# A change to a kernel

A Trainium2 kernel in Tile. Each change is traced through the code before it is run; then its result is given, and at the end why.

## The inputs

From the reference program:

~~~python
D_MODEL = 1024
BATCH = 1
SEQ = 1024
DEPTH = 2
CTX_LEN = 256
GRID_W = 64
N_EVEN = (DEPTH + 1) // 2
N_ODD = DEPTH // 2
NORM_EPS = 1e-6
F32 = jnp.float32
LRU_WIDTH = D_MODEL
LRU_HEADS = 8
LRU_HEAD_DIM = LRU_WIDTH // LRU_HEADS
LRU_CONV = 4
LRU_C = 8.0
S5_WIDTH = D_MODEL // 2
S5_GROUP = 16
S5_GROUPS = S5_WIDTH // S5_GROUP
S5_STATE = 64
S5_DT_MIN = 1e-3
S5_DT_MAX = 1e-1
EVEN_SPLITS = (LRU_WIDTH, 2 * LRU_WIDTH, 2 * LRU_WIDTH + S5_WIDTH)
EVEN_IN = 2 * LRU_WIDTH + 2 * S5_WIDTH
EVEN_MIX = LRU_WIDTH + S5_WIDTH
MLA_HEADS = 8
MLA_Q_RANK = 384
MLA_KV_RANK = 256
MLA_NOPE = 128
MLA_ROPE = 64
MLA_V = 128
MLA_WIDTH = MLA_HEADS * MLA_V
MLA_SPLITS = (MLA_Q_RANK, MLA_Q_RANK + MLA_KV_RANK, MLA_Q_RANK + MLA_KV_RANK + MLA_ROPE)
MLA_IN = MLA_Q_RANK + MLA_KV_RANK + MLA_ROPE + MLA_WIDTH
MLA_SCALE = 1.0 / math.sqrt(MLA_NOPE + MLA_ROPE)
ROPE_AXIS = MLA_ROPE // 2
ROPE_BASE = 10000.0
Q_BLOCK = 128
kernel_name = 'hybrid_rglru_s5_mla_prefix_dit'
~~~

The reference program's inputs, by name, type and shape:

~~~text
x: float32 [1, 1024, 1024]
c: float32 [1, 1024]
ctx: float32 [1, 256, 1024]
c_ctx: float32 [1024]
norm_g: float32 [2, 1024]
mod_w: float32 [2, 1024, 3072]
mod_b: float32 [2, 3072]
ev_w_in: float32 [1, 1024, 3072]
lru_conv_w: float32 [1, 4, 1024]
lru_conv_b: float32 [1, 1024]
lru_wr: float32 [1, 2, 8, 128, 128]
lru_br: float32 [1, 2, 1024]
lru_wi: float32 [1, 2, 8, 128, 128]
lru_bi: float32 [1, 2, 1024]
lru_lam: float32 [1, 2, 1024]
s5_lam_re: float32 [1, 2, 32, 64]
s5_lam_im: float32 [1, 2, 32, 64]
s5_log_dt: float32 [1, 2, 32, 64]
s5_b_re: float32 [1, 2, 32, 64, 16]
s5_b_im: float32 [1, 2, 32, 64, 16]
s5_c_re: float32 [1, 2, 32, 16, 64]
s5_c_im: float32 [1, 2, 32, 16, 64]
s5_d: float32 [1, 32, 16]
s5_glu_w: float32 [1, 512, 512]
s5_glu_b: float32 [1, 512]
ev_w_out: float32 [1, 1536, 1024]
mla_w_in: float32 [1, 1024, 1728]
mla_q_norm: float32 [1, 384]
mla_w_uq: float32 [1, 384, 1536]
mla_kv_norm: float32 [1, 256]
mla_w_ukv: float32 [1, 256, 2048]
mla_w_out: float32 [1, 1024, 1024]
final_g: float32 [1024]
~~~

## The kernel

This version passes the check below. Parts that the changes do not touch are left out, as marked.

~~~python
import math
from contextlib import ExitStack
import numpy as np
import concourse.bass as bass
import concourse.tile as tile
from concourse import mybir
F32 = mybir.dt.float32
F32R = mybir.dt.float32r
AF = mybir.ActivationFunctionType
ALU = mybir.AluOpType
PSUM = bass.MemoryType.PSUM
DRAM = bass.MemoryType.DRAM
NCTX, NLAT, NT = 256, 1024, 1280
BLK = ((0, 256), (256, 512), (768, 512))
SEG = ((0, 256, 1), (256, 1024, 0))
CH, NCH = 8, 160
EXT = NCH + 32
MAGIC = 1.5 * 2.0 ** 23
TWO_PI = float(np.float32(6.283185))
ONE_PI = TWO_PI / 2
# ... lines 21 to 26 left out
def shape_constants():
# ... lines 28 to 35 left out
    kpow = np.stack([ang, mag], 1).astype(np.float32)
    c = np.arange(NCH)[None, :]
    tau = np.where(d == 0, c, np.where(c < 32, 31 - c, 191 - c)).astype(np.float32)
    dmask = np.zeros((4, 2, 16, 16), np.float32)
# ... lines 40 to 42 left out
    row = (t // 64).astype(np.float32)[:, None] * inv
# ... lines 44 to 50 left out
    return {
        "ident": ident, "sel": np.tile(np.eye(32, 2, dtype=np.float32), (4, 1)), "kpow": kpow, "tau": tau,
# ... lines 53 to 117 left out
class Kernel:
    def __init__(self, ctx, tc, t):
        self.tc, self.nc, self.t = tc, tc.nc, t
        self.const = ctx.enter_context(tc.tile_pool(name="const", bufs=1))
        self.dram = ctx.enter_context(tc.tile_pool(name="dram", bufs=1, space=DRAM))
# ... lines 123 to 126 left out
    def pool(self, name, side="left"):
        return self.tc.alloc_tile_pool(name=name, bufs=1, side=side, reuse_waits="tile")
    def tl(self, pool, shape, tag, bufs, dtype=F32):
        self.n += 1
        return pool.tile(shape, dtype, name=f"{tag}_{self.n}", tag=tag, bufs=bufs)
    def big(self, shape=(128, NT), dtype=F32, name="b"):
        self.n += 1
        return self.slots.tile(list(shape), dtype, name=f"{name}_{self.n}", tag="big", bufs=11)
    def far(self, shape=(128, NT), dtype=F32, name="f"):
        self.n += 1
        return self.rslots.tile(list(shape), dtype, name=f"{name}_{self.n}", tag="far", bufs=16)
# ... lines 138 to 141 left out
        return self.extra.tile(list(shape), dtype, name=f"{name}_{self.n}", tag="more", bufs=7)
    def bslot(self, shape=(128, NT), dtype=F32, name="s"):
        self.n += 1
        return self.bp.tile(list(shape), dtype, name=f"{name}_{self.n}", tag="b", bufs=8)
    def bank(self, shape, tag, bufs):
        n = math.prod(shape[1:])
        p = self.tl(self.ps, [128, 512], tag, bufs)[:, 0:n]
        if len(shape) == 2:
            return p
        names = "abc"[:len(shape) - 1]
        return p.rearrange(f"p ({' '.join(names)}) -> p {' '.join(names)}", **dict(zip(names, shape[1:])))
    def split(self, raw, pool, tag, bufs, shape):
        nc = self.nc
        self.n += 1
        hi = pool.tile(shape, F32R, name=f"{tag}_hi_{self.n}", tag=tag + "h", bufs=bufs)
        nc.scalar.copy(hi, raw)
        lo = pool.tile(shape, F32R, name=f"{tag}_lo_{self.n}", tag=tag + "l", bufs=bufs)
        nc.vector.tensor_sub(lo, raw, hi.bitcast(F32))
        return hi, lo
    def weights(self, src, k, n=128):
        return self.weight_parts(self.raw_weights(src, k, n))
    def raw_weights(self, src, k, n=128):
        self.n += 1
        raw = self.wp.tile([128, k, n], F32, name=f"wraw_{self.n}", tag="wraw", bufs=1)
        self.nc.sync.dma_start(raw, src)
        return raw
    def weight_parts(self, raw):
        return self.split(raw, self.wp, "w", 2, list(raw.shape))
# ... lines 170 to 173 left out
    def mm3(self, out, w, x, start, stop):
        mm = self.nc.tensor.matmul
        mm(out, w[0], x[0], start=start, stop=False)
        mm(out, w[0], x[1], start=False, stop=False)
        mm(out, w[1], x[0], start=False, stop=stop)
# ... lines 179 to 184 left out
    def load_const(self, *names):
        nc, t = self.nc, self.t
        for name in names:
            a = self.const.tile(list(t[name].shape), F32, name=f"c_{name}", tag=f"c_{name}")
            nc.sync.dma_start(a, t[name])
            setattr(self, name, a)
    def set_const(self):
        nc, c = self.nc, self.const
        self.ones = c.tile([128, 128], F32, name="ones")
        nc.vector.memset(self.ones, 1.0)
        self.ones_r = c.tile([128, 128], F32R, name="ones_r")
        nc.vector.tensor_copy(self.ones_r, self.ones)
        self.eps = c.tile([128, 1], F32, name="eps")
        nc.vector.memset(self.eps, EPS)
        self.anew = c.tile([128, EXT], F32, name="anew")
        nc.vector.memset(self.anew, 1.0)
        nc.vector.memset(self.anew[0:64, 0:1], 0.0)
        nc.vector.memset(self.anew[64:128, EXT - 1:EXT], 0.0)
        self.half_pi = c.tile([128, 1], F32, name="half_pi")
        nc.vector.memset(self.half_pi, math.pi / 2)
        self.cs = c.tile([128, 8, 32], F32, name="cs")
        nc.vector.memset(self.cs, 0.0)
        nc.scalar.activation(self.cs[:, :, 0:2], self.cT, AF.Silu)
        self.gneg = c.tile([128, 29], F32, name="gneg")
        nc.vector.tensor_scalar(self.gneg, self.gains[:, 0:29], -1.0, None, ALU.mult)
        self.mod = {}
        for layer, part in ((0, 0), (0, 1), (0, 2), (1, 0), (1, 1), (1, 2)):
            self.mod[layer, part] = c.tile([128, 2, 8], F32, name=f"mod{layer}{part}")
    def mod_load(self, runs, alloc):
        nc, t = self.nc, self.t
        tiles = []
        for j in range(4):
            m = alloc([128, 2, 512], name="mw")
            c0 = 0
            for layer, part, k0, nk in runs:
                a = part * 1024 + 128 * k0
                nc.sync.dma_start(m[:, :, c0:c0 + 128 * nk],
                                  t["mod_w"][layer, 256 * j:256 * j + 256, a:a + 128 * nk].rearrange("(a p) c -> p a c", a=2))
                c0 += 128 * nk
            tiles.append(m)
        return tiles
    def mod_unit(self, *a):
        for _ in self.mod_steps(*a):
            pass
    def mod_steps(self, runs, tiles, alloc, tag="s5", bufs=2):
        nc = self.nc
        pm = self.bank([128, 512], tag, bufs)
        for kt in range(8):
            g = 32 * (kt % 4)
            nc.tensor.matmul(pm[g:g + 32, :], self.cs[:, kt, :], tiles[kt // 2][:, kt % 2], start=(kt < 4), stop=(kt >= 4))
        row = alloc([128, 512], name="mrow")
        nc.vector.tensor_copy(row, pm)
        yield
        pt = self.bank([128, 4, 2], tag, bufs)
        for cc in range(4):
            nc.tensor.matmul(pt[:, cc], row[:, 128 * cc:128 * cc + 128], self.sel, start=True, stop=True)
        c0 = 0
        for layer, part, k0, nk in runs:
            for i in range(2):
                nc.vector.tensor_add(self.mod[layer, part][:, i, k0:k0 + nk], pt[:, c0:c0 + nk, i],
                                     self.mod_b[:, layer, part, k0:k0 + nk])
            c0 += nk
    def norm_scale(self, layer, k0, nk):
        sc = self.mod[layer, 1]
        g = self.gneg[:, 8 * layer + k0:8 * layer + k0 + nk]
        for i in range(2):
            self.nc.vector.scalar_tensor_tensor(sc[:, i, k0:k0 + nk], sc[:, i, k0:k0 + nk], 1.0, g, ALU.add, ALU.mult)
    def neg_rstd(self, banks, r, n):
        nc = self.nc
        for ps, s, z in banks:
            nc.scalar.activation(r[:, s:s + z], ps, AF.Ln, bias=self.eps, scale=1.0 / n)
        for ps, s, z in banks:
            e = r[:, s:s + z]
            t = self.row((128, z))
            nc.scalar.activation(e, e, AF.Exp, scale=-0.5)
            nc.scalar.activation(t, e, AF.Square, scale=math.sqrt(0.5 / n))
            nc.vector.scalar_tensor_tensor(t, ps, n * EPS, t, ALU.add, ALU.mult)
            nc.vector.scalar_tensor_tensor(e, t, -1.5, e, ALU.add, ALU.mult)
        return r
    def column_sums(self, acc, n=NT, tag="g", bufs=3):
        blocks = BLK if n == NT else [(s, min(512, n - s)) for s in range(0, n, 512)]
        banks = []
        for s, z in blocks:
            p = self.bank([128, z], tag, bufs)
            self.nc.tensor.matmul(p, self.ones, acc[:, s:s + z], start=True, stop=True)
            banks.append((p, s, z))
        return banks
    def token_rstd(self, accs, n, chans, tag="g", bufs=3):
        nc = self.nc
        nb = n // 128
        ps = self.bank([128, nb], tag, bufs)
        for j in range(nb):
            for i, acc in enumerate(accs):
                nc.tensor.matmul(ps[:, j:j + 1], acc[:, 128 * j:128 * j + 128], self.ones[:, 0:1],
                                 start=i == 0, stop=i == len(accs) - 1)
        return self.rstd_of(ps, chans), n
    def rstd_of(self, ps, chans):
        nc = self.nc
        nb = ps.shape[1]
        m = self.tl(self.const, [128, 3, 10], "rstd", 2)
        e, t, h = (m[:, i, 0:nb] for i in range(3))
        nc.scalar.activation(e, ps, AF.Sqrt, bias=self.eps, scale=1.0 / chans)
        nc.vector.tensor_scalar(h, ps, 0.5 / chans, 0.5 * EPS, ALU.mult, ALU.add)
        nc.vector.reciprocal(e, e)
        nc.vector.tensor_mul(t, e, e)
        nc.vector.tensor_mul(t, t, h)
        nc.vector.scalar_tensor_tensor(e, t, -1.5, e, ALU.add, ALU.mult)
        return e
    def spread(self, rstd, tag="g", bufs=3):
        e, n = rstd
        banks = []
        for s, z in BLK if n == NT else [(s, min(512, n - s)) for s in range(0, n, 512)]:
            p = self.bank([128, z], tag, bufs)
            for a in range(0, z, 128):
                j = (s + a) // 128
                self.nc.tensor.matmul(p[:, a:a + 128], e[:, j:j + 1].to_broadcast([128, 128]), self.ident, start=True, stop=True)
            banks.append((p, s, z))
        return banks
# ... lines 303 to 319 stand in the diff
        ts(n_, th, INV_2PI, MAGIC, ALU.mult, ALU.add)
        ts(n_, n_, -MAGIC, None, ALU.add)
        stt(u, n_, -C1, th, ALU.mult, ALU.add)
        stt(u, n_, -C2, u, ALU.mult, ALU.add)
        stt(u, n_, -C3, u, ALU.mult, ALU.add)
        ts(u, u, INV_2PI, None, ALU.mult)
# ... lines 326 to 352 stand in the diff
        nc.vector.reciprocal(den, den)
# ... lines 354 to 364 stand in the diff
        nc.vector.memset(bb[:, :, 32], 0.0)
        vx = lambda *shape: self.tl(sp, [128, *shape], "vx", 4)
        b_r, b_i = vx(32, 16), vx(32, 16)
        for k, b in enumerate((b_r, b_i)):
            nc.sync.dma_start(b, t["s5bc"][:, k])
        f_r, f_i = bc(fr, 16), bc(fi, 16)
        for k, (p, q, op) in enumerate(((b_r, b_i, ALU.subtract), (b_i, b_r, ALU.add))):
            y1, y2 = vx(32, 16), vx(32, 16)
            tt(y1, f_r, p, ALU.mult)
            tt(y2, f_i, q, ALU.mult)
            tt(bb[:, k, 0:32], y1, y2, op)
        return Pre, Pim, bb, ccp
    def s5_phases(self):
        nc = self.nc
        self.phdr = self.dram.tile([16, 128, 3, 2, NCH], F32, name="phdr")
        for q in range(4):
            v, n, m = (self.big([128, 8, NCH], name=a) for a in ("phase", "cosine", "negsin"))
            turn = self.s5_u8[:, 8 * q:8 * q + 8].unsqueeze(2).to_broadcast([128, 8, NCH])
            nc.vector.tensor_tensor(v, turn, self.tau.unsqueeze(1).to_broadcast([128, 8, NCH]), ALU.mult)
            nc.vector.tensor_scalar(n, v, MAGIC, -MAGIC, ALU.add, ALU.add)
            nc.vector.tensor_sub(v, v, n)
            yield
            nc.scalar.activation(n, v, AF.Abs)
            nc.scalar.activation(m, v, AF.Sin, scale=-TWO_PI)
            nc.scalar.activation(v, v, AF.Sin, scale=TWO_PI)
            nc.scalar.activation(n, n, AF.Sin, scale=-TWO_PI, bias=self.half_pi)
            for i, a in enumerate((n, v, m)):
                nc.gpsimd.dma_start(self.phdr[4 * q:4 * q + 4, :, i].rearrange("b p g c -> p b (g c)"),
                                  a.rearrange("p (b g) c -> p b (g c)", b=4))
            yield
    def s5_weights(self, Pre, Pim, bb, ccp):
        nc, sp = self.nc, self.sp
        tt, stt = nc.vector.tensor_tensor, nc.vector.scalar_tensor_tensor
        scr = self.s5scr = self.dram.tile([16, 128, 4, 2, 128], F32, name="s5scr")
        seq = self.s5seq = self.dram.tile([32, 16, 256], F32, name="s5seq")
        vx = lambda *shape: self.tl(sp, [128, *shape], "vx", 4)
        b4 = lambda a, m: a.unsqueeze(2).to_broadcast([128, 4, m, 16])
        p4 = lambda a: a.unsqueeze(3).to_broadcast([128, 4, a.shape[2], 16])
        for Q in range(8):
            gs = slice(4 * Q, 4 * Q + 4)
            if Q % 4 == 0:
                Kt = self.tl(sp, [128, 4, 144], "s5K", 1)
                pads = []
                for k in range(2):
                    p = self.tl(sp, [128, 16, 32], "pad", 2)
                    nc.gpsimd.memset(p, 0.0)
                    hg = slice(4 * Q, 4 * Q + 16)
                    nc.vector.tensor_copy(p[0:64, :, 0:16], bb[0:64, k, hg])
                    nc.vector.tensor_copy(p[64:128, :, 16:32], bb[64:128, k, hg])
                    pads.append(p)
            Vs = []
            for k in range(2):
                V, x = vx(4, 8, 16), vx(4, 8, 16)
                pr, pi = p4(Pre[:, gs, 0:8]), p4(Pim[:, gs, 0:8])
                tt(x, pi, b4(bb[:, 1 - k, gs], 8), ALU.mult)
                tt(V, pr, b4(bb[:, k, gs], 8), ALU.mult)
                Vs.append((V, x))
                yield
            for k, (V, x) in enumerate(Vs):
                tt(V, V, x, ALU.subtract if k == 0 else ALU.add)
                pt = self.bank([128, 4, 128], "s5", 2)
                for g in range(4):
                    nc.tensor.transpose(pt[:, g], V[:, g].rearrange("p j h -> p (j h)"), self.ident)
                st = self.tl(sp, [128, 4, 128], "st", 2)
                nc.scalar.copy(st, pt)
                self.stores.append((scr[2 * Q:2 * Q + 2, :, k].rearrange("b p g n -> p b g n"),
                                    st.rearrange("p (b g) n -> p b g n", b=2)))
                yield
            Cs = []
            for k in range(2):
                C, x = vx(4, 9, 16), vx(4, 9, 16)
                pr, pi = p4(Pre[:, gs, 8:17]), p4(Pim[:, gs, 8:17])
                tt(x, pi, b4(ccp[:, 1 - k, gs], 9), ALU.mult)
                tt(C, pr, b4(ccp[:, k, gs], 9), ALU.mult)
                Cs.append((C, x))
                yield
            for k, (C, x) in enumerate(Cs):
                if k == 0:
                    tt(C, C, x, ALU.subtract)
                else:
                    stt(C, C, -1.0, x, ALU.mult, ALU.subtract)
                for b in range(2):
                    self.stores.append((scr[2 * Q + b, :, 2 + k],
                                        C[:, 2 * b:2 * b + 2, 1:9].rearrange("p g m h -> p g (m h)")))
                yield
            Cs = [C for C, _ in Cs]
            pk = self.bank([128, 144], "s5", 2)
# ... lines 452 to 454 left out
                for k in range(2):
                    C = Cs[k][:, g4].rearrange("p m h -> p (m h)")
                    nc.tensor.matmul(o[:, 16:144], pads[k][:, g % 16], C[:, 16:144], start=(k == 0), stop=(k == 1))
                for k in range(2):
                    both = bb[:, k, g:g + 2].rearrange("p g h -> p (g h)")
                    nc.tensor.matmul(o[:, 0:16], both, Cs[k][:, g4, 0], start=(k == 0), stop=(k == 1))
            nc.scalar.copy(Kt[:, Q % 4], pk)
            stt(Kt[:, Q % 4, 0:16], self.dmask, self.s5d[:, Q:Q + 1], Kt[:, Q % 4, 0:16], ALU.mult, ALU.add)
            if Q % 4 == 3:
                dst = seq[4 * Q - 12:4 * Q + 4].rearrange("(q g) h n -> g h q n", g=4)
                for g4 in range(4):
                    a = 32 * g4
                    self.stores.append((dst[g4, :, :, 128:256], Kt[a:a + 16, :, 0:128]))
                    self.stores.append((dst[g4, :, :, 0:128], Kt[a + 16:a + 32, :, 16:144]))
            yield
    def start(self, outs):
        nc, t = self.nc, self.t
        mp = self.pool("mod0")
        mw = lambda shape, name: self.tl(mp, shape, name, 6)
        unit = lambda part, u: ((0, part, 4 * u, 4),)
        xt, xp, self.n0 = [], [], []
        def load_x(n):
            for kt in range(len(xt), len(xt) + n):
                x = self.big([128, NT], name="xT")
                nc.sync.dma_start(x, t["xT"][kt])
                xt.append(x)
        def raw(nt, alloc=None):
            if not alloc:
                return self.raw_weights(t["w_in"][nt], 8)
# ... lines 484 to 509 stand in the diff
            if kt:
                nc.vector.tensor_add(acc, acc, sq)
        def normed(kt):
            x = xt[kt]
            for s, z, i in SEG:
                e = slice(s, s + z)
                nc.vector.scalar_tensor_tensor(x[:, e], x[:, e], sc[:, i, kt:kt + 1], rs[:, e], ALU.mult, ALU.mult)
        def n_parts(kt):
            x = xt[kt]
            hi, lo = self.far(dtype=F32R, name="n0hi"), self.far(dtype=F32R, name="n0lo")
            for s, z, i in SEG:
                e = slice(s, s + z)
                b = sh[:, i, kt:kt + 1]
                nc.scalar.activation(hi[:, e], x[:, e], AF.Identity, bias=b)
# ... lines 524 to 533 stand in the diff
            for kt in range(8):
# ... lines 535 to 576 stand in the diff
            next(steps, None)
            self.norm_scale(0, 4, 4)
            m.append(self.mod_load(unit(0, 1), mw))
            next(run)
# ... lines 581 to 694 stand in the diff
    def w_in(self, nts, evacs=()):
        ws = [self.weights(self.t["w_in"][nt], 8) for nt in nts]
        ps = [[self.bank([128, z], tag, 3) for _, z in BLK] for tag, _ in zip(("mm", "g"), nts)]
        def part(w, p, b, kt):
            s, z = BLK[b]
            self.mm3(p[b], (w[0][:, kt], w[1][:, kt]), tuple(a[:, s:s + z] for a in self.n0[kt]), kt == 0, kt == 7)
        if len(nts) == 1:
            for b in range(3):
                for kt in range(8):
                    part(ws[0], ps[0], b, kt)
        else:
            for kt in range(8):
                for w, p in zip(ws, ps):
                    for b in range(3):
                        part(w, p, b, kt)
        for evac, p in zip(evacs, ps):
            for b, (s, z) in enumerate(BLK):
                evac(p[b], s, z)
        return ps
    def fill(self, n=1):
        for _ in range(n):
            if self.fillers:
                self.raw_in(*self.fillers.pop(0))
    def raw_in(self, nt, out):
        nc = self.nc
        self.w_in((nt,), (self.raw_evac(out),))
    def raw_evac(self, out):
        def evac(p, s, z):
            o = self.row((128, z))
            self.nc.scalar.copy(o, p)
            self.nc.sync.dma_start(out[:, s:s + z], o)
        return evac
    def lru_prep(self):
        nc = self.nc
        lam = self.lru[:, :, 5:7]
        sp = self.big([128, 4, 8, 2], name="lrusp")
        e, s, s2, q = (sp[:, i] for i in range(4))
        tt, ts, stt = nc.vector.tensor_tensor, nc.vector.tensor_scalar, nc.vector.scalar_tensor_tensor
        nc.scalar.activation(e, lam, AF.Abs)
        nc.scalar.activation(e, e, AF.Exp, scale=-1.0)
        ts(s, e, 2.0, None, ALU.add)
        nc.vector.reciprocal(s, s)
        tt(s, s, e, ALU.mult)
        tt(s2, s, s, ALU.mult)
        ts(q, s2, 1.0 / 17, 1.0 / 15, ALU.mult, ALU.add)
        for k in (13, 11, 9, 7, 5, 3, 1):
            tt(q, q, s2, ALU.mult)
            ts(q, q, 1.0 / k, None, ALU.add)
        tt(q, q, s, ALU.mult)
        ts(e, lam, -1.0, 0.0, ALU.mult, ALU.max)
        stt(q, q, 2.0, e, ALU.mult, ALU.add)
        self.lru_s = self.const.tile([128, 2, 8, 2], F32, name="lrus")
        ts(self.lru_s[:, 0], q, -8.0, None, ALU.mult)
        ts(self.lru_s[:, 1], q, 4.0, None, ALU.mult)
# ... lines 749 to 751 left out
    def conv_in(self, h, p, b):
        s, z = BLK[b]
        if b == 0:
            self.xa[h], self.us[h] = self.big(name="xa"), [self.big(name="u")]
        self.nc.scalar.copy(self.xa[h][:, s:s + z], p)
        self.nc.scalar.activation(self.us[h][0][:, s:s + z], p, AF.Identity, bias=self.lru[:, h, 4:5], scale=self.lru[:, h, 2:3])
    def conv_tap(self, h, i):
        k, d = ((0, -2), (1, -1), (3, 1))[i]
        x, u = self.xa[h], self.us[h][0]
        for s, z, _ in SEG:
            a, b = s + max(0, -d), s + z - max(0, d)
            self.nc.vector.scalar_tensor_tensor(u[:, a:b], x[:, a + d:b + d], self.lru[:, h, k:k + 1], u[:, a:b], ALU.mult, ALU.add)
    def conv_parts(self, h):
        del self.xa[h]
        self.us[h] += self.split_big(self.us[h][0])
    def convolve(self, h, banks):
        for b, p in enumerate(banks):
            self.conv_in(h, p, b)
        for i in range(3):
            self.conv_tap(h, i)
        self.conv_parts(h)
    def s5t(self, shape, tag, bufs=1):
        return self.tl(self.sp, shape, tag, bufs)
    def recurrences(self, steps):
        nc = self.nc
        stt, scan, tt, ts = (nc.vector.scalar_tensor_tensor, nc.vector.tensor_tensor_scan, nc.vector.tensor_tensor,
                             nc.vector.tensor_scalar)
        rv = lambda v, s, z: v[:, s:s + z][:, ::-1]
        class Head:
            def __init__(x, h):
                x.h, x.r, x.i, x.a, x.raw, x.gw = h, {}, {}, {}, {}, {}
            def U(x, d):
                x.raw[d] = self.tl(self.gp, [128, 2, 128], "gwraw", 2)
                nc.sync.dma_start(x.raw[d], self.t["gate_w"][x.h, :, 2 * d:2 * d + 2])
            def V(x, d):
                x.gw[d] = self.split(x.raw.pop(d), self.gp, "gw", 2, [128, 2, 128])
            def G(x, d, q):
                o = (x.i if q else x.r)[d] = self.big(name="ri"[q])
                hi, lo = self.us[x.h][1:]
# ... lines 791 to 825 left out
            def O(x):
                lo = self.big([128, NT], F32R, name="lo")
# ... lines 828 to 894 left out
        tiles = [("gate", *gates.pop(0))]
# ... lines 896 to 900 left out
        class Tiles:
            n, b, n_raw = 0, 0, 1
            raws, ws, ps = [], [self.first], {}
            def load(x):
                if x.n_raw < len(tiles):
                    kind, i, _ = tiles[x.n_raw]
                    src, k = {"glu": (t["glu_w"], 4), "out": (t["w_out"], 6)}.get(kind, (t["w_in"], 8))
                    src = src[i // 2, :, 6 * (i % 2):6 * (i % 2) + 6] if kind == "out" else src[i]
# ... lines 909 to 914 left out
            def P(x):
# ... lines 916 to 922 left out
                src = {"glu": lambda: x.y, "out": lambda: self.mix[6 * (i % 2):6 * (i % 2) + 6]}.get(kind, lambda: self.n0)()
# ... lines 924 to 950 left out
            def X(x, i):
# ... lines 952 to 988 left out
        def run(w, n):
# ... lines 990 to 1018 left out
    def split_big(self, m, width=NT, alloc=None):
        nc, alloc = self.nc, alloc or self.big
        hi = alloc([128, width], F32R, name="hi")
        nc.scalar.copy(hi, m)
        lo = alloc([128, width], F32R, name="lo")
        nc.vector.tensor_sub(lo, m, hi.bitcast(F32))
        return hi, lo
    def layer0(self):
# ... lines 1027 to 1032 left out
        self.slots = self.pool("L")
# ... lines 1034 to 1036 left out
        steps = self.start([urows(self.udr, i) for i in range(4)])
# ... lines 1038 to 1062 left out
    def out0(self, stream):
# ... lines 1064 to 1069 left out
        self.xrs, self.x1 = {}, {}
        load_xr(0)
        for dt in range(8):
            if dt < 6:
                mw = self.mod_load(runs[dt], self.big)
            if dt == 7:
                self.x1 = {i: self.load_x1(i) for i in range(3)}
            for i in range(6):
# ... lines 1078 to 1082 left out
                if i == 3 and dt < 6:
                    unit = self.mod_steps(runs[dt], mw, self.row)
# ... lines 1085 to 1091 left out
    def norm1(self):
# ... lines 1093 to 1095 left out
        for dt in range(8):
            al = self.far if dt < 6 else self.big
            hi = al([128, NT + 2], F32R, name="n1hi")
            lo = al([128, NT + 2], F32R, name="n1lo")
# ... lines 1100 to 1102 left out
            for s, z, i in ((0, 256, 1), (258, NLAT, 0)):
                e = slice(s, s + z)
                xs = x[:, 0:256] if i else x[:, 256:]
                sc = self.mod[1, 1][:, i, dt:dt + 1]
# ... lines 1107 to 1109 left out
    def proj1(self, nt, lat, spread=False, alloc=None):
# ... lines 1111 to 1114 left out
        bias = self.wp.tile([128, 2], F32, name=f"bias{nt}", tag="bias", bufs=4)
        off = NCTX if lat else 0
        if lat:
            blocks = [(256 + 342 * i, 342) for i in range(3)]
        else:
            blocks = [(0, 258), (258, 512), (770, 512)]
        ps = [self.bank([128, z], "mm", 3) for _, z in blocks]
# ... lines 1122 to 1125 left out
        for b, kt in order:
# ... lines 1127 to 1137 left out
    def low_rank(self, nts, lat, alloc=None):
# ... lines 1139 to 1142 left out
        for m, nt in enumerate(nts):
            o, bias = self.proj1(nt, lat, alloc=alloc)
# ... lines 1145 to 1147 left out
            if m == 0:
                acc = self.big([128, n], name="acc")
# ... lines 1150 to 1155 left out
    def normed(self, os, sums, n, g0, alloc):
        nc = self.nc
        r = self.neg_rstd(sums, self.big([128, n], name="rq"), 128 * len(os))
        res = []
        for m, o in enumerate(os):
            nc.vector.scalar_tensor_tensor(o, o, self.gneg[:, g0 + m:g0 + m + 1], r, ALU.mult, ALU.mult)
            res.append(self.split_big(o, n, alloc))
        return res
# ... lines 1164 to 1176 left out
    def layer1(self):
# ... lines 1178 to 1181 left out
        kr, bias = self.proj1(0, False, True)
# ... lines 1183 to 1200 left out
    def gate1(self, h):
        g, bias = self.proj1(6 + h, True)
        self.nc.scalar.activation(g, g, AF.Silu, bias=bias[:, 1:2])
# ... lines 1204 to 1240 left out
    def load_q(self, h):
        nc = self.nc
        halves = [slice(c, c + NLAT // 2) for c in (0, NLAT // 2)]
        raw = self.qraw()
# ... lines 1245 to 1249 left out
        yield [lambda e=e: part(e) for e in halves]
# ... lines 1251 to 1259 left out
        yield [lambda e=e: part_r(e) for e in halves]
# ... lines 1261 to 1264 left out
        return sg, self.big([128, NLAT], name="oh")
# ... lines 1266 to 1287 left out
    def attention(self):
# ... lines 1289 to 1293 left out
        mm = nc.tensor.matmul
        def products(u, e, d, s, z):
            h, p_ = u
            k, q, qr, _, _ = st[h]
            c0 = 256 * p_ + 128 * e
            qs, ks = slice(c0, c0 + 128), slice(s, s + z)
            mm(d, q[0][:, qs], k[0][:, ks], start=True, stop=False)
            mm(d, q[0][:, qs], k[1][:, ks], start=False, stop=False)
            mm(d, q[1][:, qs], k[0][:, ks], start=False, stop=False)
            mm(d, qr[:, qs], self.kr[0][:, ks], start=False, stop=False)
            mm(d, qr[:, qs], self.kr[1][:, ks], start=False, stop=True)
        class Unit:
# ... lines 1306 to 1322 left out
            def E(x, e):
                sm = x.sm[e]
# ... lines 1325 to 1330 left out
            def N(x, e):
                sm = x.sm[e]
# ... lines 1333 to 1360 left out
            def Z(x):
                h, p = x.u
                _, _, _, sg, o = st[h]
# ... lines 1364 to 1370 left out
        with self.tc.manual_schedule():
# ... lines 1372 to 1375 left out
            raw = {}
            def split(n):
                w[n] = self.weight_parts(raw.pop(n))
            made = {}
            for n in range(len(units) + 2):
# ... lines 1381 to 1383 left out
                if h < 7:
                    if p == 0:
# ... lines 1386 to 1388 left out
                        pair = h // 2 + 1
# ... lines 1390 to 1424 left out
        self.os, self.x2, self.acc2, self.wo, self.last_sq = {}, {}, {}, {}, ()
# ... lines 1426 to 1444 left out
    def load_wo(self, j):
        b, dt = divmod(j, 8)
        if j % 2:
            raw = self.qraw().rearrange("p (k n) -> p k n", n=128)
            self.nc.sync.dma_start(raw, self.t["w_o"][dt])
        else:
            raw = self.raw_weights(self.t["w_o"][dt], 8)
# ... lines 1452 to 1454 left out
    def wo_steps(self, j):
        nc = self.nc
        def part(i):
            if i == 0:
                if j % 4 < 2:
                    parts = (self.tl(self.wp, [128, 8, 128], n, 2, F32R) for n in ("wh", "wl"))
# ... lines 1461 to 1477 left out
        def products(k0):
            if not p:
                p.append(self.bank([128, z], "S", 4))
            w = self.wo[j]
            for kt in range(k0, k0 + 2):
                self.mm3(p[0], (w[0][:, kt], w[1][:, kt]), tuple(self.os[b, kt][:, i, e] for i in range(2)), kt == 0, kt == 7)
            if k0 == 6:
                x = self.x2[j][:, e]
                nc.vector.scalar_tensor_tensor(x, p[0], self.mod[1, 2][:, 0, dt:dt + 1], x, ALU.mult, ALU.add)
                if dt == 0:
                    self.acc2[b] = self.tl(self.at1, [128, 512], "v", 20)
                    nc.scalar.activation(self.acc2[b][:, e], x, AF.Square)
                else:
                    sq = self.tl(self.at2, [128, z], "ph", 3)
                    nc.scalar.activation(sq, x, AF.Square)
                    if j == 15 and e.start:
                        self.last_sq = (sq,)
                    else:
                        nc.vector.tensor_add(self.acc2[b][:, e], self.acc2[b][:, e], sq)
# ... lines 1497 to 1499 left out
        (r, _, _), = self.spread(rstd, "pv", 1)
# ... lines 1501 to 1510 left out
        half, parts = slice(0, 512), (slice(0, 256), slice(256, 512))
# ... lines 1512 to 1551 left out
def program(tc, t, upto=None):
    with ExitStack() as ctx:
        k = Kernel(ctx, tc, t)
        for phase in ((k.layer0, k.layer1), (k.attention, k.release)):
            with tc.tile_pool(name="ps", bufs=1, space=PSUM, reuse_waits="tile") as k.ps:
# ... lines 1557 to 1569 left out
~~~

## The check

Each version is built for the chip and then run in the instruction-level simulator with its race detector on. The run must end, and the outputs must be finite and agree with the reference within bounds. A version can fail by a data race, a semaphore race, a deadlock, NaN or inf, wrong values, a read of memory that it has not written, or a refusal by the build. The simulator fills memory that was never written with NaN and refuses most reads of bytes that still belong to an earlier tile. Tile gives a tile its slot at its first write; tiles of one tag take their slots in the order in which the code first writes them, while other ready work may be reordered; a deadlock over slots is found when the kernel is built.

## Change 1, to the kernel above

~~~diff
--- before.py
+++ after.py
@@ -303,17 +303,17 @@
     def s5_turns(self):
         nc, c = self.nc, self.const
         tt, ts, stt = nc.vector.tensor_tensor, nc.vector.tensor_scalar, nc.vector.scalar_tensor_tensor
-        LI, LD = self.s5p[:, 1], self.s5p[:, 2]
-        sm = self.big([128, 5, 32], name="s5a")
-        dt, lr, th, n_, u = (sm[:, i] for i in range(5))
-        self.s5_rho = c.tile([128, 32], F32, name="s5rho")
-        self.s5_u8 = c.tile([128, 32], F32, name="s5u8")
+        LR, LI, LD = self.s5p[:, 0], self.s5p[:, 1], self.s5p[:, 2]
         NP = 19
+        sm = self.big([128, 9, 32], name="s5a")
+        dt, lr, th, n_, u, den, nr, x1, x2 = (sm[:, i] for i in range(9))
+        self.s5_rho, self.s5_u8, self.s5_f = (c.tile([128, *z], F32, name=n)
+                                              for n, z in (("s5rho", (32,)), ("s5u8", (32,)), ("s5f", (2, 32))))
         v, w, sn, hs = (self.big([128, 32, NP], name=n) for n in ("s5v", "s5w", "s5sin", "s5half"))
         bc = lambda a: a.unsqueeze(2).to_broadcast([128, 32, NP])
         kk = lambda i: self.kpow[:, i].unsqueeze(1).to_broadcast([128, 32, NP])
         nc.scalar.activation(dt, LD, AF.Exp)
-        tt(lr, self.s5p[:, 0], dt, ALU.mult)
+        tt(lr, LR, dt, ALU.mult)
         tt(w, bc(lr), kk(1), ALU.mult)
         nc.scalar.activation(w, w, AF.Exp)
         tt(th, LI, dt, ALU.mult)
@@ -326,27 +326,21 @@
         tt(v, bc(u), kk(0), ALU.mult)
         ts(sn, v, MAGIC, -MAGIC, ALU.add, ALU.add)
         tt(v, v, sn, ALU.subtract)
+        nc.scalar.activation(hs, v, AF.Sin, scale=ONE_PI)
+        nc.scalar.activation(sn, v, AF.Sin, scale=TWO_PI)
+        yield
         nc.vector.tensor_copy(self.s5_u8, v[:, :, 18])
         nc.vector.tensor_copy(self.s5_rho, w[:, :, 18])
-        nc.scalar.activation(hs, v, AF.Sin, scale=ONE_PI)
-        nc.scalar.activation(sn, v, AF.Sin, scale=TWO_PI)
         tt(hs, hs, hs, ALU.mult)
         ts(hs, hs, -2.0, 1.0, ALU.mult, ALU.add)
         tt(hs, hs, w, ALU.mult)
         tt(sn, sn, w, ALU.mult)
-        return hs, sn
-    def s5_small(self, hs, sn):
-        nc, t, sp = self.nc, self.t, self.sp
-        tt, ts = nc.vector.tensor_tensor, nc.vector.tensor_scalar
-        LR, LI = self.s5p[:, 0], self.s5p[:, 1]
-        sm = sp.tile([128, 7, 32], F32, name="s5small")
-        den, nr, fr, fi, x1, x2, _ = (sm[:, i] for i in range(7))
-        bc = lambda a, k: a.unsqueeze(2).to_broadcast([128, 32, k])
-        Pre, Pim = (sp.tile([128, 32, 19], F32, name=n) for n in ("s5pre", "s5pim"))
-        nc.vector.tensor_copy(Pre, hs)
-        nc.vector.tensor_copy(Pim, sn)
-        ts(nr, Pre[:, :, 17], -1.0, None, ALU.add)
-        ai = Pim[:, :, 17]
+        self.s5pow = self.dram.tile([2, 128, 32 * NP], F32, name="s5pow")
+        for i, p in enumerate((hs, sn)):
+            nc.gpsimd.dma_start(self.s5pow[i], p.rearrange("p g k -> p (g k)"))
+        yield
+        ts(nr, hs[:, :, 17], -1.0, None, ALU.add)
+        ai = sn[:, :, 17]
         tt(den, LR, LR, ALU.mult)
         tt(x1, LI, LI, ALU.mult)
         tt(den, den, x1, ALU.add)
@@ -354,11 +348,19 @@
         tt(x1, nr, LR, ALU.mult)
         tt(x2, ai, LI, ALU.mult)
         tt(x1, x1, x2, ALU.add)
-        tt(fr, x1, den, ALU.mult)
+        tt(self.s5_f[:, 0], x1, den, ALU.mult)
         tt(x1, ai, LR, ALU.mult)
         tt(x2, nr, LI, ALU.mult)
         tt(x1, x1, x2, ALU.subtract)
-        tt(fi, x1, den, ALU.mult)
+        tt(self.s5_f[:, 1], x1, den, ALU.mult)
+    def s5_small(self):
+        nc, t, sp = self.nc, self.t, self.sp
+        tt = nc.vector.tensor_tensor
+        bc = lambda a, k: a.unsqueeze(2).to_broadcast([128, 32, k])
+        Pre, Pim = (sp.tile([128, 32, 19], F32, name=n) for n in ("s5pre", "s5pim"))
+        for i, p in enumerate((Pre, Pim)):
+            nc.sync.dma_start(p.rearrange("p g k -> p (g k)"), self.s5pow[i])
+        fr, fi = self.s5_f[:, 0], self.s5_f[:, 1]
         ccp = sp.tile([128, 2, 32, 16], F32, name="s5c")
         nc.sync.dma_start(ccp, t["s5bc"][:, 2:4])
         bb = sp.tile([128, 2, 33, 16], F32, name="s5bb")
@@ -484,26 +486,28 @@
             r = alloc([128, 8, 128], name="wraw")
             nc.sync.dma_start(r, t["w_in"][nt])
             return r
-        def products(w, p, src, kt):
-            for b, (s, z) in enumerate(BLK):
+        GAP = ((0, 256), (258, 512), (770, 512))
+        WIDE = ((0, 258), *GAP[1:])
+        def products(w, p, src, kt, blocks):
+            for b, (s, z) in enumerate(blocks):
                 self.mm3(p[b], (w[0][:, kt], w[1][:, kt]), tuple(a[:, s:s + z] for a in src[kt]), kt == 0, kt == 7)
-        def pair(ws, src):
+        def pair(ws, src, blocks=BLK):
             ps = [[], []]
             for i in range(10):
                 for n, tag in enumerate(("mm", "g")):
                     k = i - 2 * n
                     if k == 0:
-                        ps[n] += [self.bank([128, z], tag, 3) for _, z in BLK]
+                        ps[n] += [self.bank([128, z], tag, 3) for _, z in blocks]
                     if 0 <= k < 8:
-                        products(ws[n], ps[n], src, k)
+                        products(ws[n], ps[n], src, k, blocks)
                 yield ps
         def x_parts(kt):
             x = xt[kt]
-            hi, lo = self.far(dtype=F32R, name="xhi"), self.far(dtype=F32R, name="xlo")
+            hi, lo = (self.far([128, NT + 2], F32R, n) for n in ("xhi", "xlo"))
             for s, z, i in SEG:
-                e = slice(s, s + z)
-                nc.scalar.activation(hi[:, e], x[:, e], AF.Copy, scale=sc[:, i, kt:kt + 1])
-                nc.vector.scalar_tensor_tensor(lo[:, e], x[:, e], sc[:, i, kt:kt + 1], hi.bitcast(F32)[:, e], ALU.mult, ALU.subtract)
+                e, g = slice(s, s + z), slice(s + 2 - 2 * i, s + z + 2 - 2 * i)
+                nc.scalar.activation(hi[:, g], x[:, e], AF.Copy, scale=sc[:, i, kt:kt + 1])
+                nc.vector.scalar_tensor_tensor(lo[:, g], x[:, e], sc[:, i, kt:kt + 1], hi.bitcast(F32)[:, g], ALU.mult, ALU.subtract)
             xp.append((hi, lo))
             sq = self.big([128, NT], name="sq") if kt else acc
             nc.scalar.activation(sq, x, AF.Square)
@@ -524,10 +528,14 @@
                 nc.vector.scalar_tensor_tensor(lo[:, e], x[:, e], b, hi.bitcast(F32)[:, e], ALU.add, ALU.subtract)
             self.n0.append((hi, lo))
         by_chunk = lambda a: a.rearrange("p (c j) -> p j c", j=CH)
-        def chunks(p, copy):
+        def chunks(p, copy, rs=None):
             o = self.big([128, CH, NCH], name="chunks")
             for q, (s, z) in zip(p, BLK):
-                copy(o[:, ::-1, s // CH:(s + z) // CH], by_chunk(q))
+                d = o[:, ::-1, s // CH:(s + z) // CH]
+                if rs is None:
+                    copy(d, by_chunk(q[:, 0:z]))
+                else:
+                    nc.vector.tensor_mul(d, by_chunk(q[:, 0:z]), by_chunk(rs[:, s:s + z]))
             return o
         def shift_of(w):
             p = self.bank([128, 4], "s5", 2)
@@ -535,42 +543,49 @@
                 nc.tensor.matmul(p, w[0][:, kt], parts[:, kt], start=kt == 0, stop=False)
                 nc.tensor.matmul(p, w[1][:, kt], parts[:, kt], start=False, stop=kt == 7)
             return p
-        def put(o, dst, shift=None):
-            if shift is not None:
-                bias = self.tl(self.const, [128, 2], "bias0", 2)
-                nc.vector.tensor_reduce(bias, shift.rearrange("p (a i) -> p i a", a=2), mybir.AxisListType.X, ALU.add)
-                for s, z, i in SEG:
-                    c = slice(s // CH, (s + z) // CH)
-                    nc.scalar.activation(o[:, :, c], o[:, :, c], AF.Identity, bias=bias[:, i:i + 1])
+        def bias_of(p, shift):
+            bias = self.tl(self.const, [128, 2], "bias0", 2)
+            if shift:
+                nc.vector.tensor_reduce(bias, p.rearrange("p (a i) -> p i a", a=2), mybir.AxisListType.X, ALU.add)
+            else:
+                nc.vector.tensor_copy(bias, p)
+            return bias
+        def put(o, dst, bias):
+            for s, z, i in SEG:
+                c = slice(s // CH, (s + z) // CH)
+                nc.scalar.activation(o[:, :, c], o[:, :, c], AF.Identity, bias=bias[:, i:i + 1])
             nc.gpsimd.dma_start(dst, o)
         with self.tc.manual_schedule():
-            self.load_const("cT")
+            self.load_const("s5p", "kpow", "cT", "sel", "mod_b", "gains")
+            self.set_const()
+            turns = self.s5_turns()
+            next(turns)
             m = [self.mod_load(unit(1, 0), mw)]
-            self.load_const("sel", "mod_b", "gains")
             raws = [raw(16)]
-            load_x(2)
+            load_x(1)
             raws.append(raw(17, self.big))
-            load_x(2)
+            load_x(3)
             m.append(self.mod_load(unit(1, 1), mw))
             load_x(4)
             self.load_const("ident")
-            self.load_const("s5p", "kpow", "tau", "lru", "dmask", "s5d")
-            self.set_const()
+            self.load_const("tau", "lru", "dmask", "s5d")
             sh, sc = self.mod[0, 0], self.mod[0, 1]
             self.mod_unit(unit(1, 0), m[0], self.row)
             self.norm_scale(0, 0, 4)
             ws = [self.weight_parts(raws[0])]
             acc = self.big([128, NT], name="acc0")
-            run = pair(ws, xp)
+            run = pair(ws, xp, GAP)
             x_parts(0)
             ws.append(self.weight_parts(raws[1]))
-            r = raw(0)
+            r = raw(18)
             m.append(self.mod_load(unit(0, 0), mw))
             next(run)
             x_parts(1)
             next(run)
             x_parts(2)
+            next(turns)
             x_parts(3)
+            next(turns, None)
             steps = self.mod_steps(unit(1, 1), m[1], self.row)
             next(steps)
             next(run)
@@ -581,114 +596,97 @@
             x_parts(4)
             x_parts(5)
             next(run)
+            w2 = [self.split(r, mp, "wx", 2, [128, 8, 128])]
+            r = raw(19)
             x_parts(6)
             x_parts(7)
             steps = self.mod_steps(unit(0, 0), m[2], self.row)
             next(run)
             next(steps)
-            hi = self.big(dtype=F32R, name="acchi")
-            nc.scalar.copy(hi, acc)
-            lo = self.far(dtype=F32R, name="acclo")
-            nc.vector.tensor_sub(lo, acc, hi.bitcast(F32))
             next(run)
             next(steps, None)
-            rs = self.far(name="rs0")
+            rs = self.big(name="rs0")
             sums = []
-            def sum_of(b, tag, bufs):
+            def sum_of(b):
                 s, z = BLK[b]
-                p = self.bank([128, z], tag, bufs)
-                for i, e in enumerate((hi, lo)):
-                    nc.tensor.matmul(p, self.ones_r, e[:, s:s + z], start=i == 0, stop=i == 1)
+                p = self.bank([128, z], "s5", 2)
+                nc.tensor.matmul(p, self.ones, acc[:, s:s + z], start=True, stop=True)
                 sums.append((p, s, z))
-            sum_of(1, "s5", 2)
-            sum_of(2, "s5", 2)
             ps = next(run)
-            o = [chunks(ps[0], nc.vector.tensor_copy)]
+            sum_of(1)
+            sum_of(2)
+            o = [chunks(ps[0], nc.scalar.copy)]
             self.neg_rstd(sums, rs, 1024)
             next(run)
-            sum_of(0, "mm", 3)
+            sum_of(0)
             self.neg_rstd(sums[2:], rs, 1024)
             ps = next(run)
+            o.append(chunks(ps[1], None, rs))
+            w2.append(self.split(r, mp, "wx", 2, [128, 8, 128]))
+            r = raw(0)
+            m.append(self.mod_load(unit(2, 0), mw))
+            run = pair(w2, xp, WIDE)
             steps = self.mod_steps(unit(0, 1), m[3], self.row)
             next(steps)
-            normed(0)
             next(steps, None)
             parts = self.const.tile([128, 8, 2, 2], F32R, name="shparts")
             shT = sh.rearrange("p i k -> p k i")
             nc.vector.tensor_copy(parts[:, :, 0], shT)
             nc.vector.tensor_sub(parts[:, :, 1], shT, parts.bitcast(F32)[:, :, 0])
-            normed(1)
-            n_parts(0)
-            o.append(chunks(ps[1], nc.scalar.copy))
-            shifts = [shift_of(w) for w in ws]
-            w2 = [self.split(r, mp, "wx", 2, [128, 8, 128])]
-            r = raw(1)
+            for kt in range(8):
+                for k in range(2):
+                    nc.scalar.copy(xp[kt][k][:, 256:258], parts[:, kt, k])
+            nc.vector.tensor_mul(o[0][:, ::-1], o[0][:, ::-1], by_chunk(rs))
+            normed(0)
             w3 = []
-            run = pair(w2, self.n0)
-            for k in range(2):
-                nc.vector.tensor_mul(o[k][:, ::-1], o[k][:, ::-1], by_chunk(rs))
-            normed(2)
-            n_parts(1)
-            for i in range(8):
+            for i in range(10):
                 ps = next(run)
                 if i == 0:
-                    w2.append(self.split(r, mp, "wx", 2, [128, 8, 128]))
-                    r = raw(18)
-                    m.append(self.mod_load(unit(2, 0), mw))
-                if i == 2:
+                    for k in range(2):
+                        put(o[k], outs[k], bias_of(shift_of(ws[k]), True))
                     m.append(self.mod_load(unit(2, 1), mw))
-                if i < 5:
-                    normed(i + 3)
-                if i < 6:
-                    n_parts(i + 2)
-                if i in (5, 7):
+                if i < 7:
+                    normed(i + 1)
+                if i in (2, 5):
+                    w3.append(self.weight_parts(r))
+                    r = raw(1 if i == 2 else 20)
+                if i in (5, 8):
                     next(steps, None)
-                if i in (4, 6):
-                    steps = self.mod_steps(unit(2, i // 2 - 2), m[2 + i // 2], self.row)
+                if i in (4, 7):
+                    steps = self.mod_steps(unit(2, (i - 4) // 3), m[4 + (i - 4) // 3], self.row)
                     next(steps)
-                if 1 <= i < 3:
-                    put(o[i - 1], outs[i - 1], shifts[i - 1])
-                if i in (5, 7):
-                    w3.append(self.weight_parts(r))
-                    r = raw(19 if i == 5 else 20)
-                if i == 6:
-                    powers = self.s5_turns()
-            phases = self.s5_phases()
-            next(phases)
-            self.xa, self.us = {}, {}
-            for b, p in enumerate(ps[0]):
-                self.conv_in(0, p, b)
-            for _ in range(2):
-                next(phases)
+                if i >= 2:
+                    n_parts(i - 2)
+                if i in (7, 9):
+                    k = i // 2 - 1
+                    bias = bias_of(ps[k - 2][0][:, 256:258], False)
+                    o.append(chunks(ps[k - 2], None, rs))
+                    put(o[k], outs[k], bias)
+            run = pair(w3, self.n0)
+            self.lru_prep()
             mp.release()
             self.gp = self.pool("gw")
             self.sp = self.pool("setup")
-            next(run)
-            ps = next(run)
-            for b, p in enumerate(ps[1]):
-                self.conv_in(1, p, b)
-            for h in range(2):
-                for i in range(3):
-                    self.conv_tap(h, i)
-                self.conv_parts(h)
-                for _ in range(2):
-                    next(phases)
-            run = pair(w3, self.n0)
-            small = None
+            self.xa, self.us = {}, {}
+            phases = self.s5_phases()
             for i in range(10):
                 ps = next(run)
                 if i == 1:
-                    small = self.s5_small(*powers)
-                if i == 2:
-                    self.lru_prep()
+                    small = self.s5_small()
+                if i < 8:
+                    next(phases)
                 if i == 7:
                     self.first = [self.tl(self.wp, [128, 8, 128], t, 2, F32R) for t in ("wh", "wl")]
                     nc.scalar.copy(self.first[0], r)
                     nc.vector.tensor_sub(self.first[1], r, self.first[0].bitcast(F32))
                 if i in (7, 9):
-                    put(chunks(ps[i // 2 - 3], nc.scalar.copy), outs[i // 2 - 1])
-            for _ in phases:
-                pass
+                    h = i // 2 - 3
+                    for b, p in enumerate(ps[h]):
+                        self.conv_in(h, p, b)
+                    for k in range(3):
+                        self.conv_tap(h, k)
+            for h in range(2):
+                self.conv_parts(h)
         return self.s5_weights(*small)
     def row(self, shape=(128, 512), name="row"):
         return self.tl(self.rp, list(shape), "row", 2)
~~~

### Trace

1. Hunks in order.
 - `s5_turns`: becomes a generator with two `yield`s. It takes five "big" tiles (`s5a`, `s5v`, `s5w`, `s5sin`, `s5half`), const tiles `s5rho`, `s5u8`, `s5f`, and DRAM `s5pow`.
 - `s5_small`: loads `Pre`, `Pim` from `s5pow` and takes `fr`, `fi` from `s5_f`.
 - `products`, `pair`: a block list, GAP or WIDE. `x_parts`: "far" tiles of NT + 2 columns.
 - `chunks`: optional multiply by `rs`. `put` takes a bias and `bias_of` is new.
 - Start of the schedule: constants and `next(turns)` come first, then loads of `m[0]`, raw 16, x0, raw 17, x1 to x3, `m[1]`, x4 to x7.
 - Middle: `next(turns)` after `x_parts(2)`, `next(turns, None)` after `x_parts(3)`. `rs` moves from "far" to "big"; the sums use `self.ones` on `acc`.
 - End: w-tiles 18 and 19 run on `xp` with WIDE, 0 and 1 on `n0`; phases and convolution move.

2. Columns of `xp`. For i=1, `g` is 0:256. For i=0, `g` is 258:1282. GAP is (0,256), (258,512), (770,512), ending at 1282, so the gap columns 256:258 are not read by the first pair. WIDE reads 0:258. The writer is `nc.scalar.copy(xp[kt][k][:, 256:258], parts[:, kt, k])`, for all 16 tiles, before the first `next(run)` of the WIDE pair. The generator body does not start at `run = pair(w2, xp, WIDE)`. No unwritten read here.

3. Values of the wide columns. `parts[:, kt, 0]` holds the high parts for i=0,1 and `parts[:, kt, 1]` the low parts. `mm3` adds w0·x0, w0·x1, w1·x0. Bank column 256+i then holds the shift product, and `bias_of(ps[k - 2][0][:, 256:258], False)` copies it to bias column i. `put` uses `bias[:, i:i + 1]`. The main columns go through `by_chunk(q[:, 0:z])` with z=256, which drops the two extra. A 258-column fp32 bank is 1032 bytes, below 2 KiB. Values agree.

4. Is `rs` complete before `chunks(ps[1], None, rs)`? `sum_of(1)`, `sum_of(2)` then `neg_rstd` fill 256:1280; `sum_of(0)` and `neg_rstd(sums[2:], rs, 1024)` fill 0:256, before that line. `tensor_mul` has one PSUM input and one SBUF input, within the PSUM page's limit of one PSUM tensor input. Closed.

5. "far" slots, 16. `x_parts` takes all 16. `n_parts(0)` needs the first two back. At i=2 the second tile's k=0 product reads `xp[0]`, and `n_parts(i - 2)` follows `next(run)` in that trip. At i=9 the k=7 product precedes `n_parts(7)`. `acclo` and the old far `rs0` are gone. Closed.

6. "wraw" and "mw". Raw 16, 18, 19, 0, 1, 20 each follow the split that frees the single "wraw" slot. "mw" has 6 slots: `m[1]`'s third tile waits for `m[0]`, freed by `mod_unit(unit(1, 0), ...)`. That unit needs `cs`, whose `cT` is loaded earlier. Mod indices: i=4 gives `m[4]`, i=7 gives `m[5]`, both loaded. Closed.

7. "big" slots: `bufs=11`. Is there room with five more tiles alive at the start? First writes in code order:
 - `next(turns)` up to the first `yield`: `s5a`, `s5w`, `s5v`, `s5sin`, `s5half`. Total 5.
 - `load_x(1)`: x0, 6. `raw(17, self.big)`: 7. `load_x(3)`: x1, x2, x3, 10.
 - `load_x(4)`: x4, 11. Then x5, x6, x7 are the 12th to 14th.
 - `x_parts(0)` writes `acc`, the 15th, by `sq = ... if kt else acc` and the Square. The first `sq` is the 16th.

8. Who frees a slot before `acc` is written?
 - `s5v`: `tensor_copy(self.s5_u8, v[:, :, 18])`, after the first yield. `s5w`: `tt(sn, sn, w, ALU.mult)`, same part. That part runs at the `next(turns)` after `x_parts(2)`.
 - `s5a`, `s5sin`, `s5half`: last used after the second yield, run after `x_parts(3)`.
 - raw 17: read by `ws.append(self.weight_parts(raws[1]))`, the line after `x_parts(0)`.
 - x0 to x4: read again by `normed` and `n_parts`, much later.
 So none of the 11 holders is finished at the point where `x_parts(0)` stands.

9. Could the wait resolve without a cycle? Raw 17 is freed only after `nc.scalar.copy(hi, raw)` on ScalarE and the `tensor_sub` on VectorE. On ScalarE that copy stands behind the Square of `x_parts(0)`. The Square waits for `acc`'s slot. All 11 slots are held, and even the first one freed belongs to x5, since tiles of one tag are first written in code order. For `acc` to follow x5, x6 and x7, four releases are needed: raw 17, `s5v`, `s5w` and one of the other three S5 tiles. The last is used only after `x_parts(3)`, and `x_parts(1)` to `x_parts(3)` add Squares of their own into "big" tiles, queued behind the first. The release of x5's slot is behind the Square, and the Square is behind x5: a cycle.

10. Does anything permit the order to change? The region is under `with self.tc.manual_schedule():`, whose body is not printed. If the written order per engine is kept, as the name and the hand-interleaved generators indicate, the cycle stands. If work could be hoisted freely, the raw 17 split and the remaining turns are independent of `acc` and would free six slots, which resolves it. The old "mw" loads wait for releases later in the code, but from work not blocked behind them on another engine, so they do not show that hoisting happens.

11. Comparison of the count with the earlier code: 8 x tiles, raw 17, `acc` and one `sq` make 11, exactly the limit. There `s5_turns` ran at i=6 of a later pair, when x tiles were already consumed by `n_parts`. Moving it to the front adds five holders with no change of `bufs=11`. The new count at `acc` is 15 with nothing released.

12. Remaining places. `s5pow` is written from GpSimd and read back on the sync queue through a DRAM tile, so the dependency is tracked by tile. The Trainium skill's "DMA: Bandwidth & Descriptors" asks for the first DMA's completion semaphore there, and that wait follows from the tracked tile. `s5_f` is written in both halves before `s5_small`. `by_chunk(rs)` on `o[0]` comes after `rs` is complete. The first pair's biases come at i=0 from `shift_of(ws[k])`, whose "w" slots are released before the splits at i=2 and i=5. No fault.

13. Weighing. The arithmetic of the gap columns, the far reuse and the mod units hold. The "big" tag is the one place that fails, and it fails before any output, at the first Square of `x_parts(0)`: 11 slots held, four more tiles due, and every release behind the blocked instruction. The forecast is a deadlock over slots found at the build, with the remaining doubt on how `manual_schedule` treats order.

Verdict before the run: it deadlocks (chance of passing: 14 in 100).

### Result

The version deadlocked.

~~~text
DeadlockException: Deadlock detected!
Tile xT_21_175 (needed by I-176, InstDMACopy from kernel.py::481) is waiting for a slot of tag 'big' of pool 'L' (bufs=11); all of that tag's slots are held by s5a_1_121, s5half_5_128, s5sin_4_127, s5v_2_125, s5w_3_126, wraw_12_157, xT_11_155, xT_13_159, xT_14_161, xT_15_163, xT_20_173.
If the tiles on a line above must be live at the same time, raise bufs= for their tag or give some of them another tag.
  line 1564, in kernel: with tile.TileContext(nc) as tc:
~~~

## Trying a fix

Steps 7 to 9 found this fault. The message's eleven holders of 'big' are the five S5 tiles, `wraw_12_157` (raw 17) and x0 to x4; `xT_21_175` is x5. The five S5 tiles, `s5a_1_121` to `s5half_5_128`, need slots outside "big".

~~~diff
--- before.py
+++ after.py
@@ -306,9 +306,9 @@
         LR, LI, LD = self.s5p[:, 0], self.s5p[:, 1], self.s5p[:, 2]
         NP = 19
-        sm = self.big([128, 9, 32], name="s5a")
+        sm = self.far([128, 9, 32], name="s5a")
         dt, lr, th, n_, u, den, nr, x1, x2 = (sm[:, i] for i in range(9))
         self.s5_rho, self.s5_u8, self.s5_f = (c.tile([128, *z], F32, name=n)
                                               for n, z in (("s5rho", (32,)), ("s5u8", (32,)), ("s5f", (2, 32))))
-        v, w, sn, hs = (self.big([128, 32, NP], name=n) for n in ("s5v", "s5w", "s5sin", "s5half"))
+        v, w, sn, hs = (self.far([128, 32, NP], name=n) for n in ("s5v", "s5w", "s5sin", "s5half"))
         bc = lambda a: a.unsqueeze(2).to_broadcast([128, 32, NP])
         kk = lambda i: self.kpow[:, i].unsqueeze(1).to_broadcast([128, 32, NP])
~~~

"big" then holds eight x tiles, raw 17, `acc` and one `sq`: exactly 11. "far" has 16 slots: five S5 tiles and eight from `x_parts(0)` to `x_parts(3)` make 13, and `next(turns, None)` ends the S5 uses before `x_parts(5)` would need a 17th. The S5 tiles are smaller than NT + 2 columns, so the tag does not grow. Later, x tiles, `rs`, `o[0]` and `o[1]` fill "big" exactly. The doubt lies in space and in left-out lines. Chance of passing: 77 in 100.

The patched version passed the check.

The run confirms that the build no longer deadlocks and that outputs agree with the reference; the patched version was not run on a chip. The patch cures the fault: all of change 1 stays, and only the tag of five S5 tiles changes. It gives up early slack in "far": the second tile of `x_parts(5)` and the four tiles of `x_parts(6)` and `x_parts(7)` now need the slots of the five S5 tiles, since no `xp` tile is released before the WIDE pair. Raising `bufs=11` is another place, at a cost in SBUF that no run tested.

## Why change 1 failed

Tiles of one tag are first written in code order, so a tile can take a slot only if the releases it and its predecessors need do not depend, directly or through an engine's order, on those first writes. The tag being full comes from the message; the cycle comes from the code and Tile's slot rule, since the message prints no edges. Before the change `s5_turns` ran after `n_parts` had consumed the x tiles, which kept "big" within its limit.

On a chip. The build stops while the instructions are being ordered, so no program exists and nothing reaches a chip.

The trace in hindsight. Steps 7 to 9 decided it, and they hold. Step 6 is false in "Raw 16, 18, 19, 0, 1, 20 each follow the split that frees the single "wraw" slot": raw 16 is the first user of that slot and follows no split; only the other five do. Step 13 places the failure "at the first Square of `x_parts(0)`"; the message names the DMA of x5 as the waiter. The result settles step 10's doubt for this case: nothing was hoisted that would free a slot. The trace named no second fault, and the run of the patched version showed none.

To carry over. When a change moves work that allocates from a shared slot tag to an earlier point, list the tag's live tiles in first-write order there, and check that no release needed for a first write waits, directly or through an engine's order, on that write.
